# A change to a kernel

A Trainium2 kernel in raw Bass for eight cores. Each change is traced through the code before it is run; then its result is given, and at the end why.

## The inputs

From the reference program:

~~~python
D_MODEL = 1024
BATCH = 8
SEQ = 2048
DEPTH = 2
DEC_BATCH = 128
DEC_SEQ = 8
PAST_LEN = 16384
PAGE_SIZE = 128
N_MIXERS = 2
POOL_WINDOWS = (2, 4, 8, 16)
N_POOL_GROUPS = len(POOL_WINDOWS)
POOL_GROUP = D_MODEL // N_POOL_GROUPS
POOL_BUF = max(POOL_WINDOWS) - 1
CHUNK = 128
D_SGU = D_MODEL
N_SGU_GROUPS = 4
SGU_GROUP = D_SGU // N_SGU_GROUPS
D_FF = 4 * D_MODEL
EPS = 1e-6
N_POOL_LAYERS = (DEPTH + 1) // 2
N_SGU_LAYERS = DEPTH // 2
kernel_name = "pool_sgu_hybrid_decode_step"
def setup_inputs(seed: int = 0) -> dict:
    key = jax.random.key(seed)
    ks = jax.random.split(key, 24)
    f32 = jnp.float32
    nrm = lambda k, s, scale: jax.random.normal(k, s, f32) * scale
    return {
        "x_prompt": nrm(ks[0], (BATCH, SEQ, D_MODEL), 1.0),
        "x_sample": nrm(ks[1], (DEC_BATCH, DEC_SEQ, D_MODEL), 1.0),
        "c_prompt": nrm(ks[2], (BATCH, D_MODEL), 1.0),
        "c_sample": nrm(ks[3], (DEC_BATCH, D_MODEL), 1.0),
        "state_pool": nrm(ks[4], (N_POOL_LAYERS, DEC_BATCH, POOL_BUF, D_MODEL), 1.0),
        "norm_g": 1.0 + nrm(ks[5], (DEPTH, 2, D_MODEL), 0.05),
        "w_ada": nrm(ks[6], (DEPTH, D_MODEL, 6 * D_MODEL), 0.5 * D_MODEL ** -0.5),
        "b_ada": nrm(ks[7], (DEPTH, 6 * D_MODEL), 0.01),
        "w_pool": nrm(ks[8], (N_POOL_LAYERS, N_POOL_GROUPS, POOL_GROUP, POOL_GROUP), POOL_GROUP ** -0.5),
        "pool_scale": 1.0 + nrm(ks[9], (N_POOL_LAYERS, D_MODEL), 0.05),
        "sgu_w_in": nrm(ks[10], (N_SGU_LAYERS, D_MODEL, 2 * D_SGU), D_MODEL ** -0.5),
        "sgu_b_in": nrm(ks[11], (N_SGU_LAYERS, 2 * D_SGU), 0.01),
        "sgu_ln_g": 1.0 + nrm(ks[12], (N_SGU_LAYERS, D_SGU), 0.05),
        "sgu_ln_b": nrm(ks[13], (N_SGU_LAYERS, D_SGU), 0.01),
        "sgu_w_sp": nrm(ks[14], (N_SGU_LAYERS, N_SGU_GROUPS, CHUNK, CHUNK), CHUNK ** -0.5),
        "sgu_b_sp": 1.0 + nrm(ks[15], (N_SGU_LAYERS, N_SGU_GROUPS, CHUNK), 0.05),
        "sgu_w_out": nrm(ks[16], (N_SGU_LAYERS, D_SGU, D_MODEL), D_SGU ** -0.5),
        "mlp_w1": nrm(ks[17], (DEPTH, D_MODEL, D_FF), D_MODEL ** -0.5),
        "mlp_w2": nrm(ks[18], (DEPTH, D_FF, D_MODEL), D_FF ** -0.5),
        "final_g": 1.0 + nrm(ks[19], (D_MODEL,), 0.05),
    }
~~~

## The kernel

This version passes the check below. Parts that the changes do not touch are left out, as marked.

~~~python
import numpy as np
import concourse.bass as bass
import concourse.mybir as mybir
from concourse.bass_utils import run_bass_kernel_spmd
F32 = mybir.dt.float32
BF16 = mybir.dt.bfloat16
ALU = mybir.AluOpType
AF = mybir.ActivationFunctionType
D = 1024
NDC = 8
TP = 2048
TS = 128
T = TP + TS
NSEQ = 17
# ... lines 15 to 19 left out
NRING = 7
NSQ = 9
GS = 5
RING = [(("ada", 0, 2), 0), (("ada", 0, 3), 1), (("wpool", 0, 0), 2), (("ada", 0, 4), 3), (("ada", 0, 5), 4),
# ... lines 24 to 37 stand in the diff
    out = np.zeros((len(PIECES), 128, 4096), np.float32)
    src = {"ada": lambda l, a: w_ada[l][:, a * 512:(a + 1) * 512], "w1": lambda l, a: w1[l][:, a * 512:(a + 1) * 512],
# ... lines 40 to 48 left out
class Signal:
# ... lines 50 to 55 left out
    def up(self, *key):
        self.n += self.step
        self.book[(self.name,) + key] = self.n
        return self.h
    def at(self, *key):
# ... lines 61 to 74 stand in the diff
    if w == "inv":
        return ("gv", 4, 2, a)
    return ({"inu": "gu", "out": "ot"}[w], 4, a * 4 + 3)
def weave(na, nb):
    j = 0
    for i in range(na):
        yield 0, i
        while j < nb and (j + 1) * na <= (i + 1) * nb:
# ... lines 83 to 90 stand in the diff
INA = ("P1", "P6", "P7", "P4")
ASLOT = {}
for _i, (_b, _g) in enumerate(steps(0)):
    ASLOT[0, _b, _g] = _i % 4
ASLOT[0, 0, GS] = ASLOT[0, 0, 4]
for _i, (_b, _g) in enumerate(steps(1)):
    ASLOT[1, _b, _g] = (_i + 2) % 4
def build(book):
    nc = bass.Bass("TRN2", target_bir_lowering=False)
    def din(name, shape):
        return nc.dram_tensor(name, list(shape), F32, kind="ExternalInput")
    def dout(name, shape):
        return nc.dram_tensor(name, list(shape), F32, kind="ExternalOutput")
# ... lines 104 to 143 left out
    ps = [nc.alloc_psum_tensor("ps%d" % i, [128, 512], F32).ap() for i in range(8)]
# ... lines 145 to 169 left out
    def mcol(l, v, dc):
        return modT[:, l, v, dc, 0:1]
    def hb(g):
        return GR[g][0] + 16 * (g + 1)
    def pv(key, b):
        return ring[SLOT[key]].rearrange("p (a b) -> p a b", b=b)
# ... lines 176 to 181 left out
    def ubuf(g):
        n = GR[g][1]
# ... lines 184 to 221 stand in the diff
        if (l, b) == (0, 0) and g >= 4:
# ... lines 223 to 247 left out
    ring_in = [dma("ring_in%d" % i) for i in range(NRING)]
# ... lines 249 to 251 left out
    tail_out, last_out, new_out, y_out = dma("tail_out"), dma("last_out"), dma("new_out"), dma("y_out")
    y_act = dma("y_out_act")
    v_out = {"P": dma("vP_out"), "S": dma("vS_out")}
    acc = sig("acc")
# ... lines 256 to 263 left out
    hid_d = sig("hidden_done")
# ... lines 265 to 270 left out
    z_d = sig("z_done")
# ... lines 272 to 275 left out
    x_d = sig("x_done")
    st_d = sig("sample_scaled")
    zl_d = sig("zl_done")
    hist_d = sig("hist_done")
    smod_d = sig("sample_mod")
# ... lines 281 to 287 left out
    t_d = sig("hidden_summed")
    ws_d = sig("weights_summed")
    add_d = sig("squares_added")
    tp_d = sig("hidden_summed_pool")
    lnr_d = sig("ln_root")
    yp_d = sig("y_pool")
    def tensor(pe):
        held = [None] * 8
        turn, rota = [0], [list(range(7))]
        read = {}
# ... lines 298 to 308 left out
        def need_piece(key):
            s = ring_in[SLOT[key]]
            pe.wait_ge(s.h, s.at(key))
# ... lines 312 to 336 left out
        def ada(l, a):
            key = ("ada", l, a)
            p = next_bank(key, mod_d, l, a, "sum")
            need_piece(key)
            if (l, a) == (0, 2):
                pe.wait_ge(silu_d.h, silu_d.at("c"))
            for jj in range(4):
                for dc in range(NDC):
                    ins = pe.matmul(p[:, jj * 32:jj * 32 + NSEQ], pv(key, 512)[:, dc, jj * 128:(jj + 1) * 128], siluT[:, dc, :],
                                    start=(dc == 0), stop=(dc == 7))
            ins.then_inc(acc.up(*key), 1)
# ... lines 348 to 395 left out
        def up(l, b, g, fc):
            key = ("w1", l, b)
            c0, n, a0 = up_cols(l, b, g)
            p = next_bank(("up", l, b, g, fc), relu_d, l, b, g, fc)
            if fc == 0:
                need_piece(key)
                if b == 0 and g == GS:
                    pe.wait_ge(smod_d.h, smod_d.at(0, 1, 2))
                elif b == 0 and l == 1 and g == 4:
                    pe.wait_ge(smod_d.h, smod_d.at(1, 1, 2))
            for dc in range(NDC):
                if b == 0 and fc == 0 and g < GS:
                    if l == 0 and dc % 2:
                        pe.wait_ge(affv_d.h, affv_d.at("m%d" % g, dc))
                    else:
                        pe.wait_ge(affa_d.h, affa_d.at("mn"[l] + "%d" % g, dc))
                ins = pe.matmul(p[:, 0:n], pv(key, 512)[:, dc, fc * 128:(fc + 1) * 128], hT[:, dc, c0:c0 + n],
                                start=(dc == 0), stop=(dc == 7))
            ins.then_inc(acc.up("up", l, b, g, fc), 1)
        def dn(l, b, g, dco, part=None):
            key = ("w2", l, b)
            _, w, a0 = up_cols(l, b, g)
            if part is not None:
                a0, w = ((0, 256), (256, 128))[part]
            name = ("dn", l, b, g, dco) if part is None else ("dn", l, b, g, dco, part)
            if g == GS or (g == 4 and w == 384):
                p = next_bank(name, st_d, *name)
            else:
                p = next_bank(name, x_d, *name)
            if dco == 0:
                need_piece(key)
            av = hidden(l, b, g)
            for fc in range(4):
                if dco == 0:
                    pe.wait_ge(hid_d.h, hid_d.at(l, b, g, fc))
# ... lines 431 to 445 stand in the diff
            a0, w = ((0, 256), (256, 128))[part]
            name = ("dn", 1, 7, 3, dco, part)
            p = ps[book.get(("bank",) + name, 0)] if k else next_bank(name, x_d, *name)
            if dco == 0:
                need_piece(("w2", 1, 6 + k))
                pe.wait_ge(hid_d.h, hid_d.at(1, 6 + k, 3, 3))
            for fc in range(4):
                ins = pe.matmul(p[:, 0:w], pv(("w2", 1, 6 + k), 1024)[:, fc, dco * 128:(dco + 1) * 128], hidden(1, 6 + k, 3)[:, fc, a0:a0 + w],
# ... lines 454 to 473 stand in the diff
                    was, k = held[b]
                    pe.wait_ge(was.h, was.at(*k))
# ... lines 476 to 487 stand in the diff
        def sp(hf):
            p = next_bank(("sp", hf), st_d, "sp", hf)
# ... lines 490 to 495 left out
            for dq in range(4):
                gi, oc = (hf * 4 + dq) // 2, dq % 2
                for cc in range(2):
                    ins = pe.matmul(p[:, dq * 128:(dq + 1) * 128], Ww[:, gi * 2 + cc, oc * 128:(oc + 1) * 128], dS[:, gi * 2 + cc, :],
# ... lines 500 to 533 left out
        def mx(g, cc):
            t0, n = GR[g]
            p = next_bank(("mx", g, cc), uv_d, g, cc)
            for tt in range(n // 128):
# ... lines 538 to 541 left out
                ins = pe.matmul(p[:, tt * 128:(tt + 1) * 128], hT[:, cc, c0:c0 + 128], wsp[:, cc // 2, kk, :], start=True, stop=True)
            ins.then_inc(acc.up("mx", g, cc), 1)
        def ot(g, dco):
# ... lines 545 to 550 left out
            for cc in range(NDC):
                if dco == 0:
                    pe.wait_ge(uv_d.h, uv_d.at(g, cc))
# ... lines 554 to 562 stand in the diff
        ada(0, 3)
# ... lines 564 to 594 left out
        for fc in range(4):
# ... lines 596 to 645 left out
        for fc in range(4):
# ... lines 647 to 650 left out
        for d in range(0, 4, 2):
            dn(0, 0, GS, d)
            dn(0, 0, GS, d + 1)
            dn(0, 1, 0, 6 + d // 2)
# ... lines 655 to 661 stand in the diff
                    up(0, b, g, i)
                    if b == 7 and (g, i) in ((2, 3), (3, 3)):
# ... lines 664 to 672 stand in the diff
                gu(0, i)
# ... lines 674 to 698 left out
        for kind, i in weave(8, 4):
# ... lines 700 to 704 left out
        for kind, i in weave(4, 8):
# ... lines 706 to 717 left out
        for kind, i in weave(4, 16):
# ... lines 719 to 722 left out
        prev = (0, 4)
        for b, g in steps(1)[5:]:
            for kind, i in weave(4, 8):
                if kind == 0:
                    up(1, b, g, i)
# ... lines 728 to 757 stand in the diff
            if i == 1:
# ... lines 759 to 765 stand in the diff
        for i in range(4):
# ... lines 767 to 770 left out
            dn3(d, 0, 0)
# ... lines 772 to 785 stand in the diff
    def vslot(who):
        return V0 + 4096 * (VTURN.index(who) % 2)
    def scalar(act):
        slots = [None] * NSQ
        turn = [0]
        def claim(lo, hi, freed, *key):
            done = []
# ... lines 793 to 798 left out
        def sq(tag, *dcs):
            t0, n = cols(tag)
            kind, g = tag[0], tag[1]
            for dc in dcs:
# ... lines 803 to 806 left out
                elif tag == "ms":
                    act.wait_ge(x_d.h, x_d.at("sp", dc // 4))
                elif kind == "m":
                    act.wait_ge(x_d.h, x_d.at("pm", int(g), dc))
                elif kind == "n":
                    act.wait_ge(x_d.h, x_d.at("ots" if g == "4" else "ot", int(g), dc))
# ... lines 813 to 821 stand in the diff
                    act.wait_ge(x_d.h, x_d.at("dn", 0, 7, int(g), dc))
# ... lines 823 to 857 left out
        def aff(tag, *dcs):
# ... lines 859 to 861 left out
            for dc in dcs:
                hs = hT[:, dc, hb(g):hb(g) + n]
                act.wait_ge(z_d.h, z_d.at(tag, dc // 2))
# ... lines 865 to 867 left out
                act.activation(out=hs, in_=hs, func=AF.Identity, bias=mcol(l, 3, dc), scale=mcol(l, 4, dc)).then_inc(affa_d.up(tag, dc), 1)
        def relu(l, b, g, fc):
# ... lines 870 to 883 stand in the diff
                    act.wait_ge(acc.h, acc.at("dn", 0, 0, GS, 7))
            elif fc == 0 and l == 1 and i >= 0:
# ... lines 886 to 888 left out
            act.activation(out=av, in_=ps[book.get(("bank", "up", l, b, g, fc), 0)][:, 0:n], func=AF.Relu).then_inc(relu_d.up(l, b, g, fc), 1)
        def hid(l, b, g, fc):
            _, n, a0 = up_cols(l, b, g)
# ... lines 892 to 894 left out
        def both(l, b, g, *fcs):
            for fc in fcs:
                relu(l, b, g, fc)
                hid(l, b, g, fc)
# ... lines 899 to 1001 left out
        root("ms")
        hid(0, 1, 1, 0)
# ... lines 1004 to 1010 stand in the diff
# ... lines 1011 to 1015 left out
        for fc in range(8):
# ... lines 1017 to 1043 left out
        for fc in range(4):
# ... lines 1045 to 1050 left out
        for fc in range(4):
            both(1, 0, 3, fc)
            aff("n4", 2 * fc, 2 * fc + 1)
# ... lines 1054 to 1060 stand in the diff
                    sq({2: "f4", 0: "f1"}[g], i)
# ... lines 1062 to 1075 left out
        for dc in range(4, 8):
# ... lines 1077 to 1080 left out
        for dc in (5, 6, 7):
# ... lines 1082 to 1087 left out
        for d in (2, 6):
# ... lines 1089 to 1115 stand in the diff
            t0, n = cols(tag)
# ... lines 1117 to 1162 left out
        def ada(l, a, what):
            vi, dc0 = (a * 4) // 8, (a * 4) % 8
            dst = modT[:, l, vi, dc0:dc0 + 4, :]
            if what == "sum":
                p = ps[book.get(("bank", "ada", l, a), 0)]
                dve.wait_ge(acc.h, acc.at("ada", l, a))
                if (l, a) == (0, 2):
                    dve.wait_ge(vec_d.h, vec_d.at("one"))
                dve.tensor_tensor(out=dst, in0=p[:, 0:128].rearrange("p (a b) -> p a b", b=32)[:, :, 0:NSEQ],
                                  in1=bcast(vcol(VBA + l * 48 + a * 4, 4), [1, 4], [0, NSEQ]), op=ALU.add).then_inc(mod_d.up(l, a, "sum"), 1)
                return
            gcol = vcol(VPS + dc0, 4) if vi == 2 else vcol(VN + (l * 2 + (0 if vi == 1 else 1)) * 8 + dc0, 4)
            dve.wait_ge(mod_d.h, mod_d.at(l, a, "sum"))
            dve.tensor_tensor(out=dst, in0=dst, in1=bcast(gcol, [1, 4], [0, NSEQ]), op=ALU.mult).then_inc(mod_d.up(l, a, "gain"), 1)
        def ada_all(l, a):
            ada(l, a, "sum")
            if a // 2 in (1, 4) or (l, a // 2) == (0, 2):
                ada(l, a, "gain")
# ... lines 1181 to 1199 left out
        def resid(kind, l, vG, dco, g, *rest, part=None):
# ... lines 1201 to 1222 left out
            if s0 is not None:
# ... lines 1224 to 1226 left out
                if added[i] is not None:
                    dve.wait_ge(x_d.h, x_d.at(*added[i]))
                added[i] = (kind + "s",) + name[1:]
                dve.tensor_tensor(out=arF(so, 128).rearrange("p (b t) -> p b t", t=8), in0=p[:, s0:s0 + 128].rearrange("p (b t) -> p b t", t=8),
                                  in1=mod_bc(l, vG, dco, 1), op=ALU.mult).then_inc(st_d.up(*name), 1)
# ... lines 1232 to 1234 left out
        def xdn(l, b, g, *dcos, part=None):
            for dco in dcos:
# ... lines 1237 to 1285 stand in the diff
            tmp = arF(off, 1024).rearrange("p (c t) -> p c t", t=128)
            t4 = arF(off, 1024).rearrange("p (c b t) -> p c b t", c=8, t=8)
            if i == 0:
                R = R1s if tag == "g4" else (rstd[RBUF[tag]][:, 0:128] if tag == "ms" else rstd[RBUF[tag]][:, 256:384])
                dve.wait_ge(root_d.h, root_d.at(tag))
                if tag == "g4":
                    dve.wait_ge(smod_d.h, smod_d.at("root"))
# ... lines 1293 to 1330 left out
                dve.tensor_tensor(out=dSf[:, 0:32, :], in0=Hf[:, 0:32, 15:23], in1=Hf[:, 0:32, 14:22], op=ALU.add).then_inc(hist_d.up("w2"), 1)
# ... lines 1332 to 1358 left out
                dve.tensor_tensor(out=xs, in0=xs, in1=t3, op=ALU.add).then_inc(x_d.up("sp", hf), 1)
# ... lines 1360 to 1408 left out
        def y(tag, *dcs):
            t0, n = cols(tag)
            for dc in dcs:
                xs = xT[:, dc, t0:t0 + n]
                dve.wait_ge(root_d.h, root_d.at(tag))
                dve.scalar_tensor_tensor(out=xs, in0=xs, scalar=vcol(VFG + dc), in1=ps[book.get(("bank", "st", tag), NORMBANK)][:, 0:n], op0=ALU.mult,
                                         op1=ALU.mult).then_inc(y_d.up(tag, dc), 1)
# ... lines 1416 to 1424 left out
                dve.tensor_tensor(out=vh, in0=vh, in1=arF(BINV, 512), op=ALU.add).then_inc(vo_d.up("add", hf, k), 1)
# ... lines 1426 to 1447 left out
        P2, P4 = poolsum(0)
# ... lines 1449 to 1568 left out
        for d in range(0, 4, 2):
            xdn(0, 0, GS, d, d + 1)
# ... lines 1571 to 1577 stand in the diff
                if b == 7 and g == 3:
# ... lines 1579 to 1582 left out
                if b == 7 and g == 4 and d:
                    if d < 5:
# ... lines 1585 to 1593 stand in the diff
                dve.wait_ge(msk_in.h, msk_in.at("m"))
# ... lines 1595 to 1601 stand in the diff
                for cc in range(8):
                    dve.scalar_tensor_tensor(out=bias[:, cc, :], in0=p[:, (cc // 2) * 128:(cc // 2 + 1) * 128], scalar=vcol(VLB + cc), in1=bias[:, cc, :],
                                             op0=ALU.mult, op1=ALU.add).then_inc(tab_d.up("bias", cc), 1)
# ... lines 1605 to 1669 left out
        prev = (0, 4)
        for b, g in steps(1)[5:]:
# ... lines 1672 to 1695 stand in the diff
            xdn(1, 7, 3, d, part=0)
# ... lines 1697 to 1704 left out
    def gpsimd(pool):
# ... lines 1706 to 1708 left out
            pool.dma_start(out=xT[:, :, t0:t0 + n], in_=d_xp.ap()[:, 8 * t0:8 * t0 + 8 * n].rearrange("p (c t) -> p c t", t=n)).then_inc(x_in[g].up("x"), 16)
# ... lines 1710 to 1715 stand in the diff
                    pool.wait_ge(acc.h, acc.at("mx", 4, 7))
                if s in slot_of:
                    was = slot_of[s]
                    if key == ("w2", 0, 1):
                        pool.wait_ge(acc.h, acc.at("pm", 4, 7))
                    elif was[0] == "wpool":
                        pool.wait_ge(poolw_d.h, poolw_d.at(7, 1))
                    else:
                        pool.wait_ge(acc.h, acc.at(*last_reader(was)))
                slot_of[s] = key
                i = PIECES.index(key)
                if key[0] == "wpool":
                    ins = pool.dma_start(out=ring[s].bitcast(F32), in_=d_wp.ap())
                else:
                    ins = pool.dma_start(out=ring[s], in_=d_wpk.ap()[i])
                ins.then_inc(ring_in[s].up(key), 16)
# ... lines 1732 to 1753 left out
        def yp(tag, dc):
            t0, n = cols(tag)
            xs = xT[:, dc, t0:t0 + n]
            pool.wait_ge(gain_d.h, gain_d.at(tag, dc))
            pool.wait_ge(rootc_d.h, rootc_d.at(tag))
            pool.tensor_tensor(out=xs, in0=xs, in1=rstd[RBUF[tag]][:, 0:n], op=ALU.mult).then_inc(yp_d.up(tag, dc), 1)
# ... lines 1760 to 1766 left out
        load(*PIECES[10:17])
# ... lines 1768 to 1777 stand in the diff
        load(("out", 1, 0))
# ... lines 1779 to 1783 left out
        for g in range(1, 5):
# ... lines 1785 to 1804 stand in the diff
        for dc in (6, 7):
            yp("f2", dc)
        for dc in (4, 5, 6, 7):
            yp("f0", dc)
        for dc in (5, 6, 7):
            yp("f3", dc)
    def sync(sp):
        sp.dma_start(out=vecs, in_=d_vecs.ap()).then_inc(vec_in.up("v"), 16)
        sp.dma_start(out=o_npsa.ap(), in_=d_spt.ap()).then_inc(tail_out.up("t"), 16)
        sp.wait_ge(zl_d.h, zl_d.at("s"))
        sp.dma_start(out=o_npp.ap(), in_=zl[:, :, 1:16]).then_inc(last_out.up("l"), 16)
        sp.wait_ge(hist_d.h, hist_d.at("s"))
        sp.dma_start(out=o_npsb.ap(), in_=arF(H3, 1024)).then_inc(new_out.up("h"), 16)
# ... lines 1818 to 1823 stand in the diff
# ... lines 1824 to 1903 left out
        xs = x_sample[16 * i:16 * i + 16].reshape(128, D)
# ... lines 1905 to 1932 left out
~~~

## The check

Each version is built for the chip and then run in the instruction-level simulator with its race detector on. The run must end, and the outputs must be finite and agree with the reference within bounds. A version can fail by a data race, a semaphore race, a deadlock, NaN or inf, wrong values, a read of memory that it has not written, or a refusal by the build. The simulator fills memory that was never written with NaN and refuses most reads of bytes that still belong to an earlier tile.

## Change 1, to the kernel above

~~~diff
--- before.py
+++ after.py
@@ -24,14 +24,15 @@
         (("ada", 0, 8), 5), (("ada", 0, 9), 0), (("ada", 0, 6), 1), (("ada", 0, 7), 2), (("w1", 0, 0), 4),
         (("ada", 0, 10), 5), (("ada", 0, 11), 0), (("w2", 0, 0), 1), (("w1", 0, 1), 2), (("ada", 0, 0), 5),
         (("ada", 0, 1), 0), (("w2", 0, 1), 3), (("ada", 1, 0), 5), (("ada", 1, 1), 0)]
-for _b in range(2, 8):
-    _s, _t = ((4, 5), (2, 3))[_b % 2]
-    RING += [(("w1", 0, _b), _s), (("w2", 0, _b), _t)]
-    RING += [(("ada", 1, _a), 1 - _a % 2) for _a in range(2 * (_b - 1), min(12, 2 * _b))]
-RING += [(("inu", 1, 0), 1), (("inu", 1, 1), 0), (("inv", 1, 0), 4), (("inv", 1, 1), 5), (("out", 1, 0), 2), (("out", 1, 1), 3)]
-RING += [(("w1", 1, 0), 1), (("w2", 1, 0), 0), (("w1", 1, 1), 4), (("w2", 1, 1), 5), (("w2", 1, 2), 2), (("w2", 1, 3), 3),
-         (("w1", 1, 2), 1), (("w1", 1, 3), 6), (("w2", 1, 4), 0), (("w1", 1, 4), 4), (("w2", 1, 5), 5), (("w1", 1, 5), 1),
-         (("w1", 1, 6), 6), (("w2", 1, 6), 2), (("w2", 1, 7), 3), (("w1", 1, 7), 4)]
+RING += [(("w1", 0, 2), 4), (("w1", 0, 3), 5), (("w2", 0, 2), 1), (("w1", 0, 4), 6), (("w2", 0, 3), 0), (("w1", 0, 5), 2),
+         (("w2", 0, 4), 3), (("w2", 0, 5), 4), (("w1", 0, 6), 5), (("ada", 1, 2), 1), (("w2", 0, 6), 0)]
+RING += [(("ada", 1, _a), 1) for _a in range(3, 7)]
+RING += [(("w1", 0, 7), 2), (("w2", 0, 7), 3), (("inu", 1, 0), 4)]
+RING += [(("ada", 1, _a), 1) for _a in range(7, 12)]
+RING += [(("inv", 1, 0), 5), (("inv", 1, 1), 0), (("inu", 1, 1), 1), (("out", 1, 0), 2), (("out", 1, 1), 3)]
+RING += [(("w1", 1, 0), 4), (("w2", 1, 0), 1), (("w1", 1, 1), 5), (("w2", 1, 1), 0), (("w2", 1, 2), 2), (("w2", 1, 3), 3),
+         (("w1", 1, 2), 4), (("w1", 1, 3), 6), (("w2", 1, 4), 1), (("w1", 1, 4), 5), (("w2", 1, 5), 0), (("w1", 1, 5), 4),
+         (("w1", 1, 6), 6), (("w2", 1, 6), 2), (("w2", 1, 7), 3), (("w1", 1, 7), 5)]
 PIECES = [k for (k, s) in RING]
 SLOT = dict(RING)
 def pack_pieces(w_ada, w_pool, w_in, w_out, w1, w2):
@@ -61,14 +62,16 @@
         if self.book["counted"]:
             return self.book[(self.name,) + key]
         return self.book.get((self.name,) + key, 1)
+def paired(l, b):
+    return 1 < b < (6, 8)[l]
 def last_reader(key):
     w, l, a = key
     if w == "ada":
         return ("ada", l, a)
-    if w == "w1" and l == 1 and a > 1:
-        return ("up", 1, a, 3, 3)
-    if w == "w2" and l == 1 and a > 1:
-        return ("pr", a // 2, 3, "P4", 3)
+    if w == "w1" and paired(l, a):
+        return ("up", l, a, 3, 3)
+    if w == "w2" and paired(l, a):
+        return ("pr", l, a // 2, 3, "P4", 3)
     if w in ("w1", "w2"):
         g = GS if (l, a) == (0, 0) else 4
         return ("up", l, a, g, 3) if w == "w1" else ("dn", l, a, g, 7)
@@ -83,8 +86,8 @@
             yield 1, j
             j += 1
 def steps(l):
-    return [(b, g) for b in range((8, 2)[l]) for g in range(5)]
-PAIRS = [(B, g) for B in range(1, 4) for g in ((4, 1, 2, 0, 3) if B == 3 else (4, 0, 1, 2, 3))]
+    return [(b, g) for b in range(8) if not paired(l, b) for g in range(5)]
+PAIRS = [[(B, g) for B in range(1, 3 + l) for g in ((4, 1, 2, 0, 3) if B == 3 else (4, 0, 1, 2, 3))] for l in range(2)]
 PRODUCTS = {"P1": (0, 0), "P2": (0, 0), "P6": (0, 1), "P5": (1, 1), "P7": (1, 1), "P3": (0, 1), "P4": (1, 0)}
 OPENS = ("P1", "P2", "P5")
 CLOSES = ("P2", "P3", "P4")
@@ -184,38 +187,38 @@
         return arB(8192 * (g % 2), 8 * n).rearrange("p (f t) -> p f t", t=n)
     def hidden(l, b, g):
         n = GR[min(g, 4)][1]
-        if l == 1 and b > 1:
-            off = 8192 * (PAIRS.index((b // 2, g)) % 2) + 8 * n * (b % 2)
+        if paired(l, b):
+            off = 8192 * ((PAIRS[l].index((b // 2, g)) + 1 - l) % 2) + 8 * n * (b % 2)
         else:
             off = 4096 * ASLOT[l, b, g]
         return arB(off, 4 * n).rearrange("p (f t) -> p f t", t=n)
     def half(g):
         return (256 if g == 4 else GR[g][1]) // 2
-    def hq(B, g, k, t):
-        return hidden(1, 2 * B + k, g)[:, :, t * half(g):(t + 1) * half(g)]
+    def hq(l, B, g, k, t):
+        return hidden(l, 2 * B + k, g)[:, :, t * half(g):(t + 1) * half(g)]
     def tsum(g, i):
         return arB(TSUM + 2048 * (i - 2), 4 * half(g)).rearrange("p (f t) -> p f t", t=half(g))
-    def wq(B, m, k):
-        return pv(("w2", 1, 2 * B + k), 1024)[:, :, m * 512:(m + 1) * 512]
-    def wsum(B, i):
+    def wq(l, B, m, k):
+        return pv(("w2", l, 2 * B + k), 1024)[:, :, m * 512:(m + 1) * 512]
+    def wsum(l, B, i):
         if B == 3:
-            return {1: wq(2, 0, 0), 2: wq(2, 0, 1), 3: wq(2, 1, 0), 4: wq(2, 1, 1)}[i]
+            return {1: wq(l, 2, 0, 0), 2: wq(l, 2, 0, 1), 3: wq(l, 2, 1, 0), 4: wq(l, 2, 1, 1)}[i]
         flat = {1: sqt[:, 0:2048], 2: sqt[:, 2048:4096], 4: rst2.bitcast(BF16)}
-        return wq(B, 1, 0) if i == 3 else flat[i].rearrange("p (f c) -> p f c", c=512)
-    def factors(B, g, p):
+        return wq(l, B, 1, 0) if i == 3 else flat[i].rearrange("p (f c) -> p f c", c=512)
+    def factors(l, B, g, p):
         if p == "P1":
-            return wq(B, 0, 0), hq(B, g, 0, 0)
+            return wq(l, B, 0, 0), hq(l, B, g, 0, 0)
         if p == "P2":
-            return wq(B, 0, 1), hq(B, g, 1, 0)
+            return wq(l, B, 0, 1), hq(l, B, g, 1, 0)
         if p == "P3":
-            return wsum(B, 4), hq(B, g, 1, 1)
+            return wsum(l, B, 4), hq(l, B, g, 1, 1)
         if p == "P4":
-            return wq(B, 1, 1), tsum(g, 4)
+            return wq(l, B, 1, 1), tsum(g, 4)
         if p == "P5":
-            return wsum(B, 1), hq(B, g, 0, 1)
+            return wsum(l, B, 1), hq(l, B, g, 0, 1)
         if p == "P6":
-            return wsum(B, 2), tsum(g, 2)
-        return wsum(B, 3), tsum(g, 3)
+            return wsum(l, B, 2), tsum(g, 2)
+        return wsum(l, B, 3), tsum(g, 3)
     def prbank(p, r):
         return (0 if p in INA else 2) + r // 2, 256 * (r % 2)
     def up_cols(l, b, g):
@@ -431,15 +434,15 @@
                 ins = pe.matmul(p[:, 0:w], pv(key, 1024)[:, fc, dco * 128:(dco + 1) * 128], av[:, fc, a0:a0 + w],
                                 start=(fc == 0), stop=(fc == 3))
             ins.then_inc(acc.up(*name), 1)
-        def dn2(name, freed, B, g, dco, a0, w):
+        def dn2(name, freed, l, B, g, dco, a0, w):
             p = next_bank(name, freed, *name)
             for k in range(2):
-                key = ("w2", 1, 2 * B + k)
+                key = ("w2", l, 2 * B + k)
                 if dco == 0:
                     need_piece(key)
-                    pe.wait_ge(hid_d.h, hid_d.at(1, 2 * B + k, g, 3))
+                    pe.wait_ge(hid_d.h, hid_d.at(l, 2 * B + k, g, 3))
                 for fc in range(4):
-                    ins = pe.matmul(p[:, 0:w], pv(key, 1024)[:, fc, dco * 128:(dco + 1) * 128], hidden(1, 2 * B + k, g)[:, fc, a0:a0 + w],
+                    ins = pe.matmul(p[:, 0:w], pv(key, 1024)[:, fc, dco * 128:(dco + 1) * 128], hidden(l, 2 * B + k, g)[:, fc, a0:a0 + w],
                                     start=(k == 0 and fc == 0), stop=(k == 1 and fc == 3))
             ins.then_inc(acc.up(*name), 1)
         def dn3(dco, part, k):
@@ -454,20 +457,20 @@
                                 start=(k == 0 and fc == 0), stop=(k == 1 and fc == 3))
             if k:
                 ins.then_inc(acc.up(*name), 1)
-        def ds(B, dco):
-            dn2(("ds", B, GS, dco), st_d, B, 4, dco, 256, 128)
-        def pr(B, g, p):
+        def ds(l, B, dco):
+            dn2(("ds", l, B, GS, dco), st_d, l, B, 4, dco, 256, 128)
+        def pr(l, B, g, p):
             n = half(g)
-            W, H = factors(B, g, p)
-            need_piece(("w2", 1, 2 * B))
-            need_piece(("w2", 1, 2 * B + 1))
+            W, H = factors(l, B, g, p)
+            need_piece(("w2", l, 2 * B))
+            need_piece(("w2", l, 2 * B + 1))
             if p in ("P1", "P2", "P3"):
-                pe.wait_ge(hid_d.h, hid_d.at(1, 2 * B + (p != "P1"), g, 3))
+                pe.wait_ge(hid_d.h, hid_d.at(l, 2 * B + (p != "P1"), g, 3))
             if p in ("P3", "P5", "P6", "P7"):
-                pe.wait_ge(ws_d.h, ws_d.at(B, {"P3": 4, "P5": 1, "P6": 2, "P7": 3}[p]))
+                pe.wait_ge(ws_d.h, ws_d.at(l, B, {"P3": 4, "P5": 1, "P6": 2, "P7": 3}[p]))
             if p in ("P4", "P5", "P6", "P7"):
                 s = t_d if B == 3 else tp_d
-                pe.wait_ge(s.h, s.at(B, g, {"P4": 4, "P5": 1, "P6": 2, "P7": 3}[p]))
+                pe.wait_ge(s.h, s.at(l, B, g, {"P4": 4, "P5": 1, "P6": 2, "P7": 3}[p]))
             for r in range(4):
                 b, c = prbank(p, r)
                 if held[b] is not None:
@@ -476,12 +479,12 @@
                     held[b] = None
                 if r % 2 == 0 and b in read:
                     pe.wait_ge(x_d.h, x_d.at(*read[b]))
-                read[b] = ("pr", B, g, p, r)
+                read[b] = ("pr", l, B, g, p, r)
                 for fc in range(4):
                     ins = pe.matmul(ps[b][:, c:c + n], W[:, fc, r * 128:(r + 1) * 128], H[:, fc, :],
                                     start=(p in OPENS and r % 2 == 0 and fc == 0),
                                     stop=(p in CLOSES and r % 2 == 1 and fc == 3), skip_group_check=True)
-                ins.then_inc(acc.up("pr", B, g, p, r), 1)
+                ins.then_inc(acc.up("pr", l, B, g, p, r), 1)
         def close_pr():
             for b in range(4):
                 held[b] = (x_d, read[b])
@@ -554,9 +557,33 @@
                 ins = pe.matmul(p[:, 0:n], pv(key, 512)[:, cc, (dco % 4) * 128:(dco % 4 + 1) * 128], ubuf(g)[:, cc, :],
                                 start=(cc == 0), stop=(cc == 7))
             ins.then_inc(acc.up(*name), 1)
-        def two(f, a, g, *js):
-            for j in js:
-                f(0, a, g, j)
+        def two_by_two(l):
+            todo = PAIRS[l][:-1] if l else PAIRS[l]
+            for j, (B, g) in enumerate(todo):
+                if j == 1:
+                    rota[0] = [4, 5, 6, 7]
+                if (l, B, g) == (1, 3, 0):
+                    rota[0] = [4, 5, 6]
+                if j == 0:
+                    for kind, i in weave(8, 8):
+                        if kind == 0:
+                            up(l, 2 * B + i // 4, g, i % 4)
+                        else:
+                            dn(l, 1, 4, i)
+                    continue
+                PB, pg = todo[j - 1]
+                nds = 8 if pg == 4 else 0
+                for kind, i in weave(8, 7 + nds):
+                    if kind == 0:
+                        up(l, 2 * B + i // 4, g, i % 4)
+                        if (l, B, g, i) == (1, 3, 0, 2):
+                            stat("f4")
+                    elif i < nds:
+                        ds(l, PB, i)
+                    else:
+                        pr(l, PB, pg, list(PRODUCTS)[i - nds])
+                if l == 0 and B == 2 and g < 4:
+                    ada(1, 2 + g)
         stat("p0")
         stat("p1")
         ada(0, 2)
@@ -655,7 +682,24 @@
         ada(1, 0)
         for d in range(4, 8):
             dn(0, 0, GS, d)
-        for b, g in steps(0)[7:]:
+        for b, g in steps(0)[7:10]:
+            for kind, i in weave(4, 8):
+                if kind == 0:
+                    up(0, b, g, i)
+                else:
+                    dn(0, b, g - 1, i)
+            if g == 3:
+                ada(1, 1)
+        two_by_two(0)
+        for kind, i in weave(4, 7):
+            if kind == 0:
+                up(0, 6, 0, i)
+            else:
+                pr(0, 2, 3, list(PRODUCTS)[i])
+        close_pr()
+        rota[0] = list(range(7))
+        ada(1, 6)
+        for b, g in steps(0)[11:]:
             pb, pg = (b, g - 1) if g else (b - 1, 4)
             for kind, i in weave(4, 8):
                 if kind == 0:
@@ -664,9 +708,9 @@
                         stat("g%d" % (g - 2))
                 else:
                     dn(0, pb, pg, i)
-            if 1 <= b <= 6 and g in (1, 3) and (b, g) != (1, 1):
-                ada(1, 2 * (b - 1) + (g == 3))
-            if (b, g) == (6, 4):
+            if b == 6 or g == 0:
+                ada(1, 6 + g if b == 6 else 11)
+            if (b, g) == (7, 1):
                 tab()
         for kind, i in weave(8, 8):
             if kind == 0:
@@ -728,30 +772,7 @@
                 else:
                     dn(1, prev[0], prev[1], i)
             prev = (b, g)
-        for B, g in PAIRS[:-1]:
-            if PAIRS.index((B, g)) == 1:
-                rota[0] = [4, 5, 6, 7]
-            if (B, g) == (3, 0):
-                rota[0] = [4, 5, 6]
-            if prev == (1, 4) and (B, g) == PAIRS[0]:
-                for kind, i in weave(8, 8):
-                    if kind == 0:
-                        up(1, 2 * B + i // 4, g, i % 4)
-                    else:
-                        dn(1, 1, 4, i)
-            else:
-                PB, pg = prev
-                nds = 8 if pg == 4 else 0
-                for kind, i in weave(8, 7 + nds):
-                    if kind == 0:
-                        up(1, 2 * B + i // 4, g, i % 4)
-                        if B == 3 and (g, i) == (0, 2):
-                            stat("f4")
-                    elif i < nds:
-                        ds(PB, i)
-                    else:
-                        pr(PB, pg, list(PRODUCTS)[i - nds])
-            prev = (B, g)
+        two_by_two(1)
         rota[0] = [4, 5]
         for i in range(4):
             up(1, 6, 3, i)
@@ -759,7 +780,7 @@
                 stat("f1")
             for j in (2 * i, 2 * i + 1):
                 if j < 7:
-                    pr(3, 0, list(PRODUCTS)[j])
+                    pr(1, 3, 0, list(PRODUCTS)[j])
         close_pr()
         turn[0] = 0
         rota[0] = [4, 5, 0, 1, 2, 3]
@@ -772,14 +793,14 @@
         for d in range(4):
             dn3(d, 0, 1)
         for d in range(4, 8):
-            dn2(("dn", 1, 7, 3, d, 0), x_d, 3, 3, d, 0, 256)
+            dn2(("dn", 1, 7, 3, d, 0), x_d, 1, 3, 3, d, 0, 256)
             if d == 4:
                 stat("f0")
         for d in range(6):
-            dn2(("dn", 1, 7, 3, d, 1), x_d, 3, 3, d, 256, 128)
+            dn2(("dn", 1, 7, 3, d, 1), x_d, 1, 3, 3, d, 256, 128)
         stat("f3")
         for d in (6, 7):
-            dn2(("dn", 1, 7, 3, d, 1), x_d, 3, 3, d, 256, 128)
+            dn2(("dn", 1, 7, 3, d, 1), x_d, 1, 3, 3, d, 256, 128)
         stat("fr")
     TILES = [(g, tt) for g in range(5) for tt in range(GR[g][1] // 128)]
     VTURN = TILES[:14] + ["smod"] + TILES[14:]
@@ -813,9 +834,9 @@
                 elif tag in ("f3", "fr"):
                     act.wait_ge(x_d.h, x_d.at("dn", 1, 7, 3, dc, "3r".index(g)))
                 elif kind == "f":
-                    act.wait_ge(x_d.h, x_d.at("pr", 3, int(g), "P3" if dc < 4 else "P4", dc % 4))
+                    act.wait_ge(x_d.h, x_d.at("pr", 1, 3, int(g), "P3" if dc < 4 else "P4", dc % 4))
                     if g == "4":
-                        act.wait_ge(x_d.h, x_d.at("dss", 3, GS, dc))
+                        act.wait_ge(x_d.h, x_d.at("dss", 1, 3, GS, dc))
                 elif g == "4":
                     act.wait_ge(x_d.h, x_d.at("dns", 0, 7, 4, dc))
                 else:
@@ -870,14 +891,16 @@
             _, n, a0 = up_cols(l, b, g)
             av = hidden(l, b, g)[:, fc, a0:a0 + n]
             act.wait_ge(acc.h, acc.at("up", l, b, g, fc))
-            if l == 1 and b > 1:
+            if paired(l, b):
                 i = -1
                 if fc == 0 and b % 2 == 0:
-                    j = PAIRS.index((b // 2, g))
-                    act.wait_ge(acc.h, acc.at(*(("pr",) + PAIRS[j - 2] + ("P4", 3) if j > 1 else ("dn", 1, 1, 2 + 2 * j, 7))))
+                    j = PAIRS[l].index((b // 2, g))
+                    act.wait_ge(acc.h, acc.at(*(("pr", l) + PAIRS[l][j - 2] + ("P4", 3) if j > 1 else ("dn", l, 1, 2 + 2 * j, 7))))
             else:
                 i = steps(l).index((b, min(g, 4)))
-            if fc == 0 and i >= 4:
+            if fc == 0 and l == 0 and 10 <= i < 14:
+                act.wait_ge(acc.h, acc.at("pr", 0, 2, 2 if i < 12 else 3, "P4", 3))
+            elif fc == 0 and i >= 4:
                 pb, pg = steps(l)[i - 4]
                 act.wait_ge(acc.h, acc.at("dn", l, pb, pg, 7))
                 if (l, pb, pg) == (0, 0, 4):
@@ -1004,7 +1027,12 @@
         both(0, 1, 1, 1, 2)
         both(0, 0, GS, *range(4))
         both(0, 1, 1, 3)
-        for b, g in steps(0)[7:]:
+        for b, g in steps(0)[7:10]:
+            both(0, b, g, *range(4))
+        for B, g in PAIRS[0]:
+            for i in range(8):
+                both(0, 2 * B + i // 4, g, i % 4)
+        for b, g in steps(0)[10:]:
             for fc in range(4):
                 both(0, b, g, fc)
                 if b == 7 and (g, fc) in ((2, 3), (3, 3)):
@@ -1054,7 +1082,7 @@
         both(1, 0, 4, *range(4))
         for b, g in steps(1)[5:]:
             both(1, b, g, *range(4))
-        for B, g in PAIRS[:-1]:
+        for B, g in PAIRS[1][:-1]:
             for i in range(8):
                 both(1, 2 * B + i // 4, g, i % 4)
                 if B == 3 and g in (2, 0):
@@ -1089,27 +1117,30 @@
             act.wait_ge(y_d.h, y_d.at("fr", d + 1))
             oo = 8 * t0 + d * n
             act.dma_start(out=o_y.ap()[:, oo:oo + 2 * n].rearrange("p (c t) -> p c t", t=n), in_=xT[:, d:d + 2, t0:t0 + n]).then_inc(y_act.up("fr", d), 16)
-    def hidden_sums(eng, done, B, g):
-        j = PAIRS.index((B, g))
+    def hidden_sums(eng, done, l, B, g):
+        j = PAIRS[l].index((B, g))
         for k in range(2):
-            eng.wait_ge(hid_d.h, hid_d.at(1, 2 * B + k, g, 3))
-        if j == 0:
+            eng.wait_ge(hid_d.h, hid_d.at(l, 2 * B + k, g, 3))
+        if j == 0 and l == 0:
+            eng.wait_ge(x_d.h, x_d.at("sp", 1))
+            eng.wait_ge(smod_d.h, smod_d.at(0, 1, 2))
+        elif j == 0:
             for who in ("P", "S"):
                 eng.wait_ge(v_out[who].h, v_out[who].at("v"))
         def freed(p):
             if j:
-                eng.wait_ge(acc.h, acc.at("pr", *PAIRS[j - 1], p, 3))
-        B11, B12, B21, B22 = hq(B, g, 0, 0), hq(B, g, 0, 1), hq(B, g, 1, 0), hq(B, g, 1, 1)
+                eng.wait_ge(acc.h, acc.at("pr", l, *PAIRS[l][j - 1], p, 3))
+        B11, B12, B21, B22 = hq(l, B, g, 0, 0), hq(l, B, g, 0, 1), hq(l, B, g, 1, 0), hq(l, B, g, 1, 1)
         freed("P7")
-        eng.tensor_tensor(out=tsum(g, 3), in0=B22, in1=B12, op=ALU.subtract).then_inc(done.up(B, g, 3), 1)
-        eng.wait_ge(done.h, done.at(B, g, 3))
-        eng.tensor_tensor(out=B12, in0=B12, in1=B11, op=ALU.subtract).then_inc(done.up(B, g, 1), 1)
+        eng.tensor_tensor(out=tsum(g, 3), in0=B22, in1=B12, op=ALU.subtract).then_inc(done.up(l, B, g, 3), 1)
+        eng.wait_ge(done.h, done.at(l, B, g, 3))
+        eng.tensor_tensor(out=B12, in0=B12, in1=B11, op=ALU.subtract).then_inc(done.up(l, B, g, 1), 1)
         freed("P6")
-        eng.wait_ge(done.h, done.at(B, g, 1))
-        eng.tensor_tensor(out=tsum(g, 2), in0=B22, in1=B12, op=ALU.subtract).then_inc(done.up(B, g, 2), 1)
+        eng.wait_ge(done.h, done.at(l, B, g, 1))
+        eng.tensor_tensor(out=tsum(g, 2), in0=B22, in1=B12, op=ALU.subtract).then_inc(done.up(l, B, g, 2), 1)
         freed("P4")
-        eng.wait_ge(done.h, done.at(B, g, 2))
-        eng.tensor_tensor(out=tsum(g, 4), in0=B21, in1=tsum(g, 2), op=ALU.subtract).then_inc(done.up(B, g, 4), 1)
+        eng.wait_ge(done.h, done.at(l, B, g, 2))
+        eng.tensor_tensor(out=tsum(g, 4), in0=B21, in1=tsum(g, 2), op=ALU.subtract).then_inc(done.up(l, B, g, 4), 1)
     def vector(dve):
         pend = [None]
         def z(tag, *ds):
@@ -1237,49 +1268,62 @@
                 resid("dn", l, 5, dco, g, l, b, part=part)
             if g >= 4 and dcos[-1] == 7:
                 flush()
-        def wsq(B, i):
+        def wsq(l, B, i):
             for k in range(2):
-                s = ring_in[SLOT["w2", 1, 2 * B + k]]
-                dve.wait_ge(s.h, s.at(("w2", 1, 2 * B + k)))
+                s = ring_in[SLOT["w2", l, 2 * B + k]]
+                dve.wait_ge(s.h, s.at(("w2", l, 2 * B + k)))
             if B == 1 and i == 1:
-                dve.wait_ge(acc.h, acc.at("st", "n4"))
+                dve.wait_ge(acc.h, acc.at("st", ("ms", "n4")[l]))
             if B == 1 and i == 4:
-                dve.wait_ge(smod_d.h, smod_d.at(1, 1, 0))
-                dve.wait_ge(z_d.h, z_d.at("n4", 3))
+                dve.wait_ge(smod_d.h, smod_d.at(l, 1, 0))
+                dve.wait_ge(z_d.h, z_d.at(("m4", "n4")[l], 3))
             if B == 2 and i != 3:
-                dve.wait_ge(acc.h, acc.at("pr", 1, 3, {1: "P5", 2: "P6", 4: "P3"}[i], 3))
+                dve.wait_ge(acc.h, acc.at("pr", l, 1, 3, {1: "P5", 2: "P6", 4: "P3"}[i], 3))
             if B == 3:
-                dve.wait_ge(acc.h, acc.at("pr", 2, 3, {1: "P1", 2: "P2", 3: "P7", 4: "P4"}[i], 3))
+                dve.wait_ge(acc.h, acc.at("pr", l, 2, 3, {1: "P1", 2: "P2", 3: "P7", 4: "P4"}[i], 3))
             if B < 3 and i == 3:
-                dve.wait_ge(acc.h, acc.at("ds", B, GS, 7))
+                dve.wait_ge(acc.h, acc.at("ds", l, B, GS, 7))
             if i == 1:
-                a, b, op = wq(B, 1, 0), wq(B, 1, 1), ALU.add
+                a, b, op = wq(l, B, 1, 0), wq(l, B, 1, 1), ALU.add
             elif i == 2:
-                dve.wait_ge(ws_d.h, ws_d.at(B, 1))
-                a, b, op = wsum(B, 1), wq(B, 0, 0), ALU.subtract
+                dve.wait_ge(ws_d.h, ws_d.at(l, B, 1))
+                a, b, op = wsum(l, B, 1), wq(l, B, 0, 0), ALU.subtract
             elif i == 3:
-                dve.wait_ge(ws_d.h, ws_d.at(B, 1))
-                a, b, op = wq(B, 0, 0), wq(B, 1, 0), ALU.subtract
+                dve.wait_ge(ws_d.h, ws_d.at(l, B, 1))
+                a, b, op = wq(l, B, 0, 0), wq(l, B, 1, 0), ALU.subtract
             else:
-                dve.wait_ge(ws_d.h, ws_d.at(B, 2))
-                a, b, op = wq(B, 0, 1), wsum(B, 2), ALU.subtract
-            dve.tensor_tensor(out=wsum(B, i), in0=a, in1=b, op=op).then_inc(ws_d.up(B, i), 1)
-        def xpr(B, g, p):
+                dve.wait_ge(ws_d.h, ws_d.at(l, B, 2))
+                a, b, op = wq(l, B, 0, 1), wsum(l, B, 2), ALU.subtract
+            dve.tensor_tensor(out=wsum(l, B, i), in0=a, in1=b, op=op).then_inc(ws_d.up(l, B, i), 1)
+        def xpr(l, B, g, p):
             n, (m, t) = half(g), PRODUCTS[p]
             t0 = GR[g][0] + t * n
             for r in range(4):
                 b, c = prbank(p, r)
                 dco = 4 * m + r
                 xs = xT[:, dco, t0:t0 + n]
-                dve.wait_ge(acc.h, acc.at("pr", B, g, p, r + 1 - r % 2))
+                dve.wait_ge(acc.h, acc.at("pr", l, B, g, p, r + 1 - r % 2))
                 if p in ("P2", "P3", "P7"):
-                    dve.wait_ge(x_d.h, x_d.at("pr", B, g, {"P2": "P1", "P3": "P6", "P7": "P5"}[p], r))
-                dve.scalar_tensor_tensor(out=xs, in0=ps[b][:, c:c + n], scalar=mcol(1, 5, dco), in1=xs, op0=ALU.mult,
-                                         op1=ALU.add).then_inc(x_d.up("pr", B, g, p, r), 1)
-        def xds(B):
+                    dve.wait_ge(x_d.h, x_d.at("pr", l, B, g, {"P2": "P1", "P3": "P6", "P7": "P5"}[p], r))
+                dve.scalar_tensor_tensor(out=xs, in0=ps[b][:, c:c + n], scalar=mcol(l, 5, dco), in1=xs, op0=ALU.mult,
+                                         op1=ALU.add).then_inc(x_d.up("pr", l, B, g, p, r), 1)
+        def xds(l, B):
             for dco in range(8):
-                resid("ds", 1, 5, dco, GS, B)
+                resid("ds", l, 5, dco, GS, l, B)
             flush()
+        def xpair(l, B, g):
+            if B == 3:
+                hidden_sums(dve, t_d, l, B, g)
+            if g == 4:
+                xds(l, B)
+                if B < 3:
+                    wsq(l, B, 3)
+            for p in PRODUCTS:
+                xpr(l, B, g, p)
+                if g == 3 and B == 1 and p in ("P7", "P3", "P4"):
+                    wsq(l, 2, {"P7": 1, "P3": 2, "P4": 4}[p])
+                if l == 1 and g == 3 and B == 2 and p in ("P5", "P7", "P3", "P4"):
+                    wsq(l, 3, {"P5": 1, "P7": 2, "P3": 3, "P4": 4}[p])
         def smod(l, k, i):
             tag, off = {(0, 1): ("ms", V0), (1, 0): ("g4", vslot("smod")), (1, 1): ("n4", BIAS)}[l, k]
             vA, vS = (1, 0) if k == 0 else (4, 3)
@@ -1571,7 +1615,20 @@
             xdn(0, 1, 0, 6 + d // 2)
         ada_all(1, 0)
         xdn(0, 0, GS, 4, 5, 6, 7)
-        for b, g in steps(0)[7:]:
+        for b, g in steps(0)[7:10]:
+            xdn(0, b, g - 1, *range(8))
+            if g == 3:
+                ada_all(1, 1)
+        xdn(0, 1, 4, *range(8))
+        for i in (1, 2, 4):
+            wsq(0, 1, i)
+        for j, (B, g) in enumerate(PAIRS[0]):
+            if j > 6:
+                ada_all(1, j - 5)
+            xpair(0, B, g)
+        ada_all(1, 5)
+        ada_all(1, 6)
+        for b, g in steps(0)[11:]:
             pb, pg = (b, g - 1) if g else (b - 1, 4)
             for d in range(8):
                 xdn(0, pb, pg, d)
@@ -1585,9 +1642,9 @@
                         z("g1", d - 1)
                     else:
                         aff("g1", *((0, 1), (2, 3, 4), (5, 6, 7))[d - 5])
-            if 1 <= b <= 6 and g in (1, 3) and (b, g) != (1, 1):
-                ada_all(1, 2 * (b - 1) + (g == 3))
-            if (b, g) == (5, 4):
+            if b == 6 or g == 0:
+                ada_all(1, 6 + g if b == 6 else 11)
+            if (b, g) == (6, 4):
                 w32 = arF(V0, 1024).rearrange("p (g k t) -> p g k t", g=4, k=2)
                 m32 = arF(V0 + 4096, 256).rearrange("p (k t) -> p k t", k=2)
                 dve.wait_ge(wsp_in.h, wsp_in.at("w"))
@@ -1595,7 +1652,7 @@
                 dve.wait_ge(new_out.h, new_out.at("h"))
                 for gi in range(4):
                     dve.tensor_tensor(out=wsp[:, gi, :, :], in0=w32[:, gi, :, :], in1=m32, op=ALU.mult).then_inc(tab_d.up("wsp", gi), 1)
-            if (b, g) == (6, 4):
+            if (b, g) == (7, 1):
                 p = ps[book.get(("bank", "tab"), 0)]
                 dve.wait_ge(acc.h, acc.at("tab"))
                 dve.wait_ge(bsp_in.h, bsp_in.at("b"))
@@ -1672,24 +1729,13 @@
             for d in range(8):
                 xdn(1, prev[0], prev[1], d)
                 if (b, g) == (1, 2) and d in (1, 3, 5):
-                    wsq(1, {1: 1, 3: 2, 5: 4}[d])
+                    wsq(1, 1, {1: 1, 3: 2, 5: 4}[d])
             prev = (b, g)
         xdn(1, 1, 4, *range(8))
-        for B, g in PAIRS[:-1]:
-            if B == 3:
-                hidden_sums(dve, t_d, B, g)
-            if g == 4:
-                xds(B)
-                if B < 3:
-                    wsq(B, 3)
-            for p in PRODUCTS:
-                xpr(B, g, p)
-                if g == 3 and B == 1 and p in ("P7", "P3", "P4"):
-                    wsq(2, {"P7": 1, "P3": 2, "P4": 4}[p])
-                if g == 3 and B == 2 and p in ("P5", "P7", "P3", "P4"):
-                    wsq(3, {"P5": 1, "P7": 2, "P3": 3, "P4": 4}[p])
-                if (B, g) == (3, 2) and p in ("P7", "P3"):
-                    y("f4", *((0, 1, 2, 3) if p == "P7" else (4, 5, 6, 7)))
+        for B, g in PAIRS[1][:-1]:
+            xpair(1, B, g)
+            if (B, g) == (3, 2):
+                y("f4", *range(8))
         y("f1", *range(8))
         y("f2", *range(6))
         for d in range(8):
@@ -1710,6 +1756,10 @@
         def load(*keys):
             for key in keys:
                 s = SLOT[key]
+                if key == ("w1", 0, 4):
+                    pool.wait_ge(acc.h, acc.at("sp", 1))
+                    pool.wait_ge(x_d.h, x_d.at("sp", 1))
+                    pool.wait_ge(new_out.h, new_out.at("h"))
                 if key == ("w1", 1, 3):
                     pool.wait_ge(smod_d.h, smod_d.at(1, 1, 2))
                     pool.wait_ge(vo_d.h, vo_d.at("add", 1, 1))
@@ -1768,10 +1818,21 @@
         pool.wait_ge(acc.h, acc.at("pm", 4, 7))
         pool.dma_start(out=arB(WW, 2048), in_=d_wp.ap()).then_inc(poolw_in.up("w"), 16)
         pool.dma_start(out=arB(HH, 2944), in_=d_spT.ap()).then_inc(hist_in.up("h"), 16)
-        load(*PIECES[17:29])
-        pool.wait_ge(acc.h, acc.at("sp", 1))
+        load(*PIECES[17:26])
+        for B, g in PAIRS[0]:
+            if (B, g) == (1, 3):
+                load(("w2", 0, 5))
+            if B == 2:
+                if g == 4:
+                    load(("w1", 0, 6), ("ada", 1, 2), ("w2", 0, 6))
+                else:
+                    load(("ada", 1, 3 + g))
+            hidden_sums(pool, tp_d, 0, B, g)
+        load(("w1", 0, 7), ("w2", 0, 7), ("inu", 1, 0))
+        pool.wait_ge(acc.h, acc.at("up", 0, 4, 3, 3))
         pool.dma_start(out=binv, in_=bass.AP(d_binv, 0, [[0, 128], [1, 1024]])).then_inc(binv_in.up("b"), 16)
-        load(*PIECES[29:45])
+        load(*[("ada", 1, a) for a in range(7, 12)])
+        load(("inv", 1, 0), ("inv", 1, 1), ("inu", 1, 1))
         add("g0", *range(1, 8))
         pool.wait_ge(const_d.h, const_d.at("mhalf"))
         add("g1", *range(1, 8))
@@ -1785,20 +1846,20 @@
             if g < 3:
                 add("g%d" % (g + 2), *range(1, 8))
             if g == 4:
-                load(*PIECES[47:49])
+                load(("w1", 1, 0), ("w2", 1, 0))
             for tt in range(GR[g][1] // 128):
                 lnr(g, tt)
             if g < 4:
                 add("n%d" % (g - 1), *range(1, 8))
-        load(*PIECES[49:58])
-        for B, g in PAIRS[:10]:
+        load(("w1", 1, 1), ("w2", 1, 1), ("w2", 1, 2), ("w2", 1, 3), ("w1", 1, 2), ("w1", 1, 3), ("w2", 1, 4), ("w1", 1, 4), ("w2", 1, 5))
+        for B, g in PAIRS[1][:10]:
             if (B, g) == (1, 3):
-                load(*PIECES[58:60])
+                load(("w1", 1, 5), ("w1", 1, 6))
             if (B, g) == (2, 4):
-                load(*PIECES[60:62])
+                load(("w2", 1, 6), ("w2", 1, 7))
             if (B, g) == (2, 3):
-                load(PIECES[62])
-            hidden_sums(pool, tp_d, B, g)
+                load(("w1", 1, 7))
+            hidden_sums(pool, tp_d, 1, B, g)
         add("f4", *range(1, 8))
         add("f1", *range(1, 8))
         add("f2", *range(1, 8))
@@ -1818,6 +1879,7 @@
         sp.wait_ge(smod_d.h, smod_d.at(0, 1, 2))
         sp.wait_ge(x_d.h, x_d.at("sp", 1))
         sp.wait_ge(new_out.h, new_out.at("h"))
+        sp.wait_ge(acc.h, acc.at("pr", 0, 2, 3, "P4", 3))
         sp.dma_start(out=arF(V0, 1024).rearrange("p (g k t) -> p g k t", g=4, k=2), in_=d_wsp.ap()).then_inc(wsp_in.up("w"), 16)
         sp.dma_start(out=arF(V0 + 4096, 256).rearrange("p (k t) -> p k t", k=2), in_=d_msk.ap()).then_inc(msk_in.up("m"), 16)
         sp.dma_start(out=arF(BIAS, 1024), in_=bass.AP(d_bsp, 0, [[0, 128], [1, 1024]])).then_inc(bsp_in.up("b"), 16)
~~~

### Trace

**Step 1. The diff, hunk by hunk.**
- RING: new order and slots for layer 0 blocks 2 to 7, `ada` 1 and the layer 1 pieces.
- `paired`, `last_reader`, `steps`, `PAIRS`: layer 0 blocks 2 to 5 become two pairs (B=1, 2), with keys now carrying `l`.
- `hidden`, `hq`, `wq`, `wsum`, `factors`: an `l` argument; pair parity is `j + 1 - l`.
- `dn2`, `ds`, `pr` (PE): keys with `l`.
- `two_by_two(l)`: replaces the layer 1 loop. It sets `rota` to four banks and issues `ada(1, 2 + g)` for l=0, B=2.
- PE main: steps [7:10], `two_by_two(0)`, a drain of pair (2,3), `ada(1, 6)`, steps [11:]; `tab` moves.
- ACT: `relu` waits, the order of `both`, `sq` keys.
- `hidden_sums`, `wsq`, `xpr`, `xds`, `xpair` (DVE and Pool): `l` keys and first-use waits.
- DVE main: pair loop with `ada_all(1, j - 5)`; `y("f4")` after its pair.
- Pool: load order, a guard for `("w1", 0, 4)`, sums for layer 0, the `binv` wait.
- Sync: one more wait before the mask loads.

**Step 2. Ring and Pool order.** PIECES[17] is `ada 1 0`, [19] `w1 0 2` and [25] `w2 0 4`, so `load(*PIECES[17:26])` ends at `w2 0 4`. Could a load wait for something Pool has yet to feed?
- `w2 0 4` (slot 3) waits for `w2 0 1`'s reader `dn 0 1 4 7`, issued in pair trip 0, which needs only `w1 0 2` and `w1 0 3`, loaded earlier.
- At j=4 `w2 0 5` (slot 4) waits for `up 0 2 3 3` in PE trip 4. PE's products there are of pair j=3, whose sums precede in Pool.
- At j=5 `ada 1 2` (slot 1) and `w2 0 6` (slot 0) wait for `pr 0 1 3 P4 3`, whose sums Pool did at j=4.
- At j=6 `ada 1 3` waits for the matmuls of `ada 1 2`, at the end of PE trip 6. That trip runs products of j=5, already summed.

No cycle through Pool appears.

**Step 3. Hidden slots.** Pair j=0 sits at byte 8192 (step slots 2 and 3), last used by (1,1), i=6, and (1,2), i=7. `relu` waits for `("dn", l, 1, 2 + 2 * j, 7)`, which is `dn 0 1 2 7`. Pair j=1 at byte 0 covers (1,3) and (1,4), and waits for `dn 0 1 4 7`. At j=9 parity gives offset 0. Steps i=10 and 11 use slots 2 and 3 after pair j=8 and wait for `pr 0 2 2 P4 3`; i=12 and 13 use slots 0 and 1 and wait for `pr 0 2 3 P4 3`. These reuses are covered by `10 <= i < 14`.

**Step 4. Weight sums.** `wsq(0, 1, i)` takes `sqt` after `st ms`, and `rst2` after `smod 0 1 0` and `z m4 3`. `wsq(0, 2, i)` for i=1, 2 and 4 runs inside `xpair(0, 1, 3)` and needs `w2 0 5`, which Pool loads at j=4 without needing that DVE call. i=3 overwrites `wq(.., 1, 0)` only after `ds .. 7` and after ws 1 has read it. That holds.

**Step 5. PSUM banks of the pair phase.** Products use banks 0 to 3 through `prbank`. From j=1, `rota[0] = [4, 5, 6, 7]`, and ups, `ds` and `ada` take banks from it with `next_bank`. Its body is left out; what shows is `turn, rota = [0], [list(range(7))]` and `held`, and the `pr` code waits on `was.h, was.at(*k)` when a bank is held. Rotation through the list is the reading these names give. In trip 1 the eight `ds` are drained by `xds`, which precedes `xpr` on DVE, so those banks come free without needing later products.

**Step 6. The `ada` inside the pair loop.** PE: `if l == 0 and B == 2 and g < 4: ada(1, 2 + g)`. The first is at j=6, pair (2,0): `ada(1, 2)` takes, say, bank 4 through `next_bank(key, mod_d, l, a, "sum")`, so bank 4 is held until DVE's `ada` "sum" increments `mod_d`. When does DVE do that? Its loop reads:

`if j > 6: ada_all(1, j - 5)` then `xpair(0, B, g)`.

So `ada_all(1, 2)` is at j=7, after the whole of `xpair(0, 2, 0)` (j=6). That `xpair` waits, product by product, on `acc.at("pr", 0, 2, 0, p, ..)`, and PE issues those products in trip j=7, after `ada(1, 2)`.

**Step 7. PE trip j=7 by hand.** `weave(8, 7)` yields `1, j` while (j+1)*8 <= (i+1)*7:
- i=0: 8 <= 7 is false, so up 0 only.
- i=1: 8 <= 14, so up 1, then product 0 (P1).
- i=2: 16 <= 21, so up 2, then product 1 (P2).
- i=3: 24 <= 28, so up 3, then product 2 (P6).

With `ada(1, 2)` on bank 4, up 0 takes 5, up 1 takes 6, up 2 takes 7 and up 3 takes 4 again. Up 3 must wait for `mod_d.at(1, 2, "sum")`. PE stands there with only P1 and P2 issued. DVE finishes P1 and P2 and stops at `dve.wait_ge(acc.h, acc.at("pr", 0, 2, 0, "P6", 1))`. P6 is behind up 3 on PE's queue; `ada_all(1, 2)` is behind P6, P5, P7, P3 and P4 on DVE's. Each waits for the other.

**Step 8. Is there a way out?** Which bank of the four comes first does not matter, because four consecutive allocations after `ada` return to its bank. Products do not draw on `rota`, pair (2,0) has no `ds` (`nds = 8 if pg == 4 else 0`), and no `stat` comes in between. ACT's relus free only the ups' banks. The ups run in program order: the Trainium skill on TensorE says matmuls start and complete in program order, with only LDWEIGHTS pulled ahead, so P6 cannot overtake up 3. Without the wait, up 3 would overwrite bank 4 before DVE had read it, so skipping it would not help either. The same shape returns at the end: `ada(1, 5)` closes trip 9 and is read only after `xpair` of j=9, while the drain issues four ups between the products.

**Step 9. The other places.** Outside the pair loop, `ada(1, 1)` is issued at (1,3) with seven banks, and DVE reads it right after `xdn(0, 1, 2)`, whose matmuls PE issued before it, so no cycle forms. For steps [11:], `ada_all` follows `xdn` in the order PE issues. Layer 1's pair loop has no `ada`.

**Step 10. Weighing.** The ring, the hidden slots and the weight sums close. The `ada` in the pair loop does not: PE's fourth up of trip j=7 waits for DVE, and DVE waits for products behind that up. It happens on every schedule, given a rotation over four banks; the unseen body of `next_bank` is the only reservation. The forecast is a hang in the layer 0 pair phase.

Verdict before the run: it deadlocks (chance of passing: 10 in 100).

### Result

The version deadlocked.

~~~text
DeadlockException: Deadlock detected!
simulate(): machine quiescent with 5 timeline(s) still parked — deadlock:
  Core 0: PE waits for DVE, DVE waits for PE.
  Core 0: PE is stuck at I-3742 (EventSemaphore, just before kernel.py:415): mod_done (Sem143) is 20 and must be >= 21. DVE I-15186 (TensorTensor, kernel.py:1202) would add 1, but comes 49 instructions after I-15137, where DVE is stuck; 13 more instructions would add to it.
  Core 0: DVE is stuck at I-15137 (EventSemaphore, just before kernel.py:1308): acc (Sem128) is 451 and must be >= 454. PE I-3750 (Matmult, kernel.py:415) would add 1, but comes 8 instructions after I-3742, where PE is stuck; 1096 more instructions would add to it.
  Core 0: SP is stuck at I-18557 (EventSemaphore, just before kernel.py:1883): acc (Sem128) is 451 and must be >= 583. PE I-3750 (Matmult, kernel.py:415) would add 1, but comes 8 instructions after I-3742, where PE is stuck; 1096 more instructions would add to it.
  Core 0: ACT is stuck at I-12352 (EventSemaphore, just before kernel.py:912): acc (Sem128) is 451 and must be >= 452. PE I-3750 (Matmult, kernel.py:415) would add 1, but comes 8 instructions after I-3742, where PE is stuck; 1096 more instructions would add to it.
  Core 0: PL is stuck at I-18029 (EventSemaphore, just before kernel.py:1780): acc (Sem128) is 451 and must be >= 477. PE I-3750 (Matmult, kernel.py:415) would add 1, but comes 8 instructions after I-3742, where PE is stuck; 1096 more instructions would add to it.
~~~

## Trying a fix

Steps 6 and 7 found this fault: PE's wait for `mod_done` 21 is up 3 of trip 7 asking for `mod_d.at(1, 2, "sum")`. DVE's `acc` 454 is that up at 452 and P6's r=0 and r=1. DVE must read each `ada` before the `xpair` whose products follow it on PE.

~~~diff
--- before.py
+++ after.py
@@ -1624,8 +1624,7 @@
             wsq(0, 1, i)
         for j, (B, g) in enumerate(PAIRS[0]):
-            if j > 6:
-                ada_all(1, j - 5)
+            if j > 5:
+                ada_all(1, j - 4)
             xpair(0, B, g)
-        ada_all(1, 5)
         ada_all(1, 6)
         for b, g in steps(0)[11:]:
~~~

DVE takes `ada` 2 to 5 at j=6 to 9, ahead of that pair's `xpair`. PE issues each at the end of the same trip, which needs only the earlier pair's products, already read. The bank is thus freed before the next trip's fourth up, and `ada(1, 5)` before the drain. No count changes. The risk is a fault the hang hid later, such as the moved table loads, a reused ring slot or bank 7 before the `g` statistics. Chance of passing: 72 in 100.

The patched version passed the check.

The pass confirms that the earlier reads break the cycle in the pair loop; it was not run on a chip. The patch cures the fault and makes DVE wait for nothing that the pair's P1 did not already stand behind on PE. The drain's knot was mended too, but no run tested that part alone. "DVE must read each `ada` before the `xpair`" is too strict: a read between P2 and P6 would also free the bank.

## Why change 1 failed

A bank taken from a rotation has to be read by its evacuating engine before that engine waits for work queued behind the allocation that returns to the bank. The rule comes from the code; the body of `next_bank` is not printed. Before the change, layer 0 had seven banks and in the `steps(0)[7:]` loop DVE's order followed PE's, and layer 1's pair loop held no `ada`. A chip would hang too (not run): the waits are real.

The trace in hindsight. The forecast was right, for the right cause. Steps 6 and 7 decided it, and they hold.

The 49 DVE instructions from I-15137 up to, but not including, I-15186 match P6 to P4 plus one wait. Steps 5 and 7 rested on a guess about `next_bank`; the stop at the fourth up supports rotation over four banks. Step 8's second knot, `ada(1, 5)` in the drain, was not reached in the failing run; by the code it is real, and the patched version lacks it.

The pass also agrees with step 10, which found that the ring, the hidden slots and the weight sums close.

To carry over. When a result takes its PSUM bank from a rotation, count the allocations until its bank returns and check that the evacuating engine reads it before it waits for any work issued behind that allocation.
